# A change to a kernel

A Trainium2 kernel in Tile for eight cores. Each change is traced through the code before it is run; then its result is given, and at the end why.

## The reference

~~~python
import math, functools
import jax, jax.numpy as jnp
from jax import lax
import numpy as np
D_MODEL = 4096
BATCH = 1
SEQ = 256
DEPTH = 1
CHUNK = 64
LEFT_CHUNKS = 8
BAND = LEFT_CHUNKS + 1
ATT_WIDTH = D_MODEL // 2
CONV_WIDTH = D_MODEL - ATT_WIDTH
N_HEADS = 16
HEAD_DIM = ATT_WIDTH // N_HEADS
MAX_REL = 256
CONV_K = 31
PLE_DIM = 256
EPS = 1e-6
NEG_INF = -1e30
IN_COLS = 4 * ATT_WIDTH + 3 * CONV_WIDTH
kernel_name = "hymba_chunked_attn_conformer_conv_block"
def rms_norm(x, g):
    xf = x.astype(jnp.float32)
    y = xf * lax.rsqrt(jnp.mean(xf * xf, axis=-1, keepdims=True) + EPS)
    return (y * g.astype(jnp.float32)).astype(x.dtype)
def layer_norm(x, g, b):
    xf = x.astype(jnp.float32)
    mu = jnp.mean(xf, axis=-1, keepdims=True)
    xc = xf - mu
    var = jnp.mean(xc * xc, axis=-1, keepdims=True)
    y = xc * lax.rsqrt(var + EPS) * g.astype(jnp.float32) + b.astype(jnp.float32)
    return y.astype(x.dtype)
def rel_bias(table):
    i = np.arange(CHUNK)[:, None, None]
    j = np.arange(BAND)[None, :, None]
    k = np.arange(CHUNK)[None, None, :]
    dist = (LEFT_CHUNKS - j) * CHUNK + i - k
    idx = np.clip(dist, -MAX_REL, MAX_REL) + MAX_REL
    return table[:, idx].astype(jnp.float32)
def chunked_attention(q, k, v, table):
    B, T, H, Dh = q.shape
    NC = T // CHUNK
    qc = (q * (Dh ** -0.5)).reshape(B, NC, CHUNK, H, Dh)
    pad = ((0, 0), (LEFT_CHUNKS * CHUNK, 0), (0, 0), (0, 0))
    kc = jnp.pad(k, pad).reshape(B, NC + LEFT_CHUNKS, CHUNK, H, Dh)
    vc = jnp.pad(v, pad).reshape(B, NC + LEFT_CHUNKS, CHUNK, H, Dh)
    s = jnp.stack(
        [jnp.einsum('bcqhd,bckhd->bhcqk', qc, kc[:, j:j + NC],
                    preferred_element_type=jnp.float32) for j in range(BAND)],
        axis=4)
    s = s + rel_bias(table)[None, :, None]
    valid = (np.arange(NC)[:, None] - LEFT_CHUNKS + np.arange(BAND)[None, :]) >= 0
    s = jnp.where(valid[None, None, :, None, :, None], s, NEG_INF)
    pr = jax.nn.softmax(s.reshape(B, H, NC, CHUNK, BAND * CHUNK), axis=-1)
    pr = pr.reshape(B, H, NC, CHUNK, BAND, CHUNK).astype(v.dtype)
    o = functools.reduce(
        lambda acc, t: acc + t,
        [jnp.einsum('bhcqk,bckhd->bcqhd', pr[:, :, :, :, j], vc[:, j:j + NC]) for j in range(BAND)])
    return o.reshape(B, T, H * Dh)
def conv_module(a, g, w_dw, b_dw, ln_g, ln_b, w_pw, b_pw):
    u = a * jax.nn.sigmoid(g)
    u = jnp.pad(u, ((0, 0), (CONV_K - 1, 0), (0, 0)))
    u = lax.conv_general_dilated(
        u, w_dw[:, None, :], window_strides=(1,), padding='VALID',
        dimension_numbers=('NWC', 'WIO', 'NWC'),
        feature_group_count=CONV_WIDTH) + b_dw
    u = jax.nn.silu(layer_norm(u, ln_g, ln_b))
    return u @ w_pw + b_pw
def setup_float32(seed: int = 0) -> dict:
    key = jax.random.key(0)
    ks = jax.random.split(key, 20)
    n = jax.random.normal
    f = jnp.float32
    return {
        "x": n(ks[0], (BATCH, SEQ, D_MODEL), f),
        "p": n(ks[1], (DEPTH, BATCH, SEQ, PLE_DIM), f),
        "norm_in_g": 1.0 + 0.05 * n(ks[2], (DEPTH, D_MODEL), f),
        "w_in": n(ks[3], (DEPTH, D_MODEL, IN_COLS), f) * D_MODEL ** -0.5,
        "rel_table": 0.1 * n(ks[4], (DEPTH, N_HEADS, 2 * MAX_REL + 1), f),
        "w_dw": n(ks[5], (DEPTH, CONV_K, CONV_WIDTH), f) * CONV_K ** -0.5,
        "b_dw": 0.02 * n(ks[6], (DEPTH, CONV_WIDTH), f),
        "conv_ln_g": 1.0 + 0.05 * n(ks[7], (DEPTH, CONV_WIDTH), f),
        "conv_ln_b": 0.02 * n(ks[8], (DEPTH, CONV_WIDTH), f),
        "w_pw": n(ks[9], (DEPTH, CONV_WIDTH, CONV_WIDTH), f) * CONV_WIDTH ** -0.5,
        "b_pw": 0.02 * n(ks[10], (DEPTH, CONV_WIDTH), f),
        "attn_out_g": 1.0 + 0.05 * n(ks[11], (DEPTH, ATT_WIDTH), f),
        "conv_out_g": 1.0 + 0.05 * n(ks[12], (DEPTH, CONV_WIDTH), f),
        "w_out": n(ks[13], (DEPTH, D_MODEL, D_MODEL), f) * D_MODEL ** -0.5,
        "ple_norm_g": 1.0 + 0.05 * n(ks[14], (DEPTH, D_MODEL), f),
        "w_ple_gate": n(ks[15], (DEPTH, D_MODEL, D_MODEL), f) * D_MODEL ** -0.5,
        "b_ple_gate": 0.02 * n(ks[16], (DEPTH, D_MODEL), f),
        "w_ple": n(ks[17], (DEPTH, PLE_DIM, D_MODEL), f) * PLE_DIM ** -0.5,
        "final_g": 1.0 + 0.05 * n(ks[18], (D_MODEL,), f),
    }
def reference_float32(x, p, norm_in_g, w_in, rel_table, w_dw, b_dw, conv_ln_g, conv_ln_b,
              w_pw, b_pw, attn_out_g, conv_out_g, w_out, ple_norm_g, w_ple_gate,
              b_ple_gate, w_ple, final_g):
    B, T, _ = x.shape
    h = x
    for i in range(DEPTH):
        xn = rms_norm(h, norm_in_g[i])
        proj = xn @ w_in[i]
        q, k, v, z_a, a_c, g_c, z_c = jnp.split(
            proj, np.cumsum([ATT_WIDTH] * 4 + [CONV_WIDTH] * 2)[:6].tolist(), axis=-1)
        shp = (B, T, N_HEADS, HEAD_DIM)
        y_a = chunked_attention(q.reshape(shp), k.reshape(shp), v.reshape(shp), rel_table[i])
        y_a = rms_norm(y_a, attn_out_g[i]) * jax.nn.silu(z_a)
        y_c = conv_module(a_c, g_c, w_dw[i], b_dw[i], conv_ln_g[i], conv_ln_b[i], w_pw[i], b_pw[i])
        y_c = rms_norm(y_c, conv_out_g[i]) * jax.nn.silu(z_c)
        h = h + jnp.concatenate([y_a, y_c], axis=-1) @ w_out[i]
        gate = jax.nn.sigmoid(rms_norm(h, ple_norm_g[i]) @ w_ple_gate[i] + b_ple_gate[i])
        h = h + gate * (p[i] @ w_ple[i])
    return rms_norm(h, final_g)
_drawn_inputs = setup_float32
def setup_float32(seed=0):
    import zlib
    import numpy as np
    out = dict(_drawn_inputs(seed))
    spreads = {}
    factors = {'b_dw': 3.814,
     'conv_ln_g': 2.827,
     'conv_ln_b': 8.0,
     'b_pw': 5.087,
     'attn_out_g': 3.434,
     'conv_out_g': 3.451,
     'ple_norm_g': 27.21,
     'b_ple_gate': 64.0}
    for name, (base, spread) in spreads.items():
        noise = np.random.default_rng([zlib.crc32(name.encode()), seed]).standard_normal(out[name].shape)
        drawn = base * np.exp(spread * noise) if base else spread * noise
        out[name] = __import__('jax').numpy.asarray(drawn.astype(out[name].dtype))
    for name, factor in factors.items():
        out[name] = (out[name] * factor).astype(out[name].dtype)
    return out
def setup_inputs():
    return {k: jnp.asarray(v).astype(jnp.bfloat16) for k, v in setup_float32(0).items()}
def reference(**inputs):
    out = reference_float32(**{k: v.astype(jnp.float32) for k, v in inputs.items()})
    return jax.tree.map(lambda v: v.astype(jnp.bfloat16), out)
~~~

## The kernel

This version passes the check below. Parts that the changes do not touch are left out, as marked.

~~~python
import concourse.bass as bass
import concourse.tile as tile
from concourse import mybir
from concourse.kernels.custom_comms.operand import DstId, remote_transfer
from concourse.libnrt import PhysicalAddress, get_dma_mask_from_physical, logical_to_physical_core_id
from concourse.masks import make_identity
BF = mybir.dt.bfloat16
F32 = mybir.dt.float32
AF = mybir.ActivationFunctionType
ALU = mybir.AluOpType
AX = mybir.AxisListType
ENG = mybir.EngineType
CORES = ("core_a", "core_b", "hbm")
EPS = 1e-6
NEG = -1e30
def input_shard_spec():
    return {
        "rel_table": (None, CORES, None),
        "w_dw": (None, None, CORES),
        "b_dw": (None, CORES),
        "conv_ln_g": (None, CORES),
        "conv_ln_b": (None, CORES),
# ... lines 23 to 33 left out
def kernel(tc: tile.TileContext, ins: dict, outs: list) -> None:
    nc = tc.nc
    out = outs[0]
    with (
        tc.sbuf_pool(name="const", bufs=1) as cp,
        tc.sbuf_pool(name="wgt", bufs=1) as wp,
        tc.sbuf_pool(name="work", bufs=1) as sb,
        tc.psum_pool(name="ps", bufs=1) as pp,
    ):
        _body(tc, nc, ins, out, cp, wp, sb, pp)
def _body(tc, nc, ins, out, cp, wp, sb, pp):
    x = ins["x"][0]
    w_in = ins["w_in"][0]
    def ct(shape, dt, name):
        return cp.tile(shape, dt, name=name, tag=name)
    def wt(shape, dt, name, tag=None, bufs=1):
        return sb.tile(shape, dt, name=name, tag=tag or name, bufs=bufs)
    def acc(name):
        return pp.tile([128, 512], F32, name=name, tag="acc", bufs=5)
    def trp(shape, dt, name):
        return pp.tile(shape, dt, name=name, tag="tr", bufs=3)
    def wchunk(shape, name):
        return wp.tile(shape, BF, name=name, tag="w", bufs=19)
# ... lines 57 to 59 left out
    ya_full = ct([128, 8, 520], BF, "ya_all")
    ya_all = ya_full[:, :, 0:516]
    yc_full = ct([128, 8, 520], BF, "yc_all")
    yc_all = yc_full[:, :, 0:516]
# ... lines 64 to 66 left out
    h_all = [s_full, h1_all]
    o_all = [ya_full[:], yc_full[:]]
    with (
        tc.manual_schedule(engines={ENG.PE, ENG.SP, ENG.DVE, ENG.Activation, ENG.Pool}),
        tc.collective(
            replica_groups=[list(range(8))],
            shared_outs=[t[:] for t in (xr, st_all, s_full, ya_full, yc_full, h1_all)],
            sems=10,
        ) as cc,
    ):
        def exchange(i, dst, src):
            inc = cc.remote_dma_broadcast_einops(
                dst[:].bitcast(mybir.dt.uint16) if dst.dtype == BF else dst[:], src[:].bitcast(mybir.dt.uint16) if src.dtype == BF else src[:], remote_sem=cc.sems[i], repeat="R p f -> S p R f"
            )
            cc.wait_inc(cc.sems[i], inc, acquire=[dst[:]])
        vec0 = ct([20, 128], BF, "vec0")
        warm = ct([128, 512], BF, "warm")
        nc.vector.memset(warm[:], 0.0)
        wps = acc("warm_ps")
        def warm_up(n):
            for _ in range(n):
                nc.tensor.matmul(wps[:], lhsT=warm[:, 0:128], rhs=warm[:], start=True, stop=True)
# ... lines 89 to 92 left out
        def load_x(ci):
            xc = wt([128, 2, 512], BF, f"xs{ci}", "xs", 5)
            cols = slice(ci * 512, ci * 512 + 512) if ci < 2 else bass.ds(own0 + (ci - 2) * 512, 512)
            (nc.scalar if ci < 2 else nc.sync).dma_start(out=xc[:], in_=x[:, cols].rearrange("(t p) k -> p t k", p=128))
            if ci == 0:
                nc.scalar.dma_start(out=vec0[0:8, :], in_=ins["norm_in_g"][0, 0:1024].rearrange("(a b) -> a b", b=128))
            xs.append(xc)
        def rows_of(ci):
            return ci * 512 if ci < 2 else own0 + (ci - 2) * 512 if ci < 5 else oth0 + (ci - 5) * 512
        def w_rows(ci, n, col):
            r = rows_of(ci)
            return w_in[slice(r, r + n) if ci < 2 else bass.ds(r, n), bass.ds(pid * 256 + col, 256)].rearrange("(c p) n -> p c n", p=128)
        def gate_dma(dma, behind):
            if behind is not None:
                tc.add_manual_dep(dma.ins, behind.ins.name, mybir.DependencyInfo(mybir.DependencyClass.Sync, mybir.DependencyReason.DATA),
                                  reason="the exchange goes first")
        def load_wa(ci, behind=None):
            wc = wchunk([128, 4, 512], f"wa{ci}")
            for g in range(2):
                if ci == 0:
                    for c in (2 * g, 2 * g + 1):
                        rows = w_in[c * 128:(c + 1) * 128, bass.ds(pid * 256 + 8192, 256)]
                        rows = bass.AP(rows.tensor, rows.offset, [rows.ap[0], [2048, 2], [1, 256]])
                        nc.sync.dma_start(out=wc[:, c, :].rearrange("p (g n) -> p g n", n=256), in_=rows)
                    continue
                if ci != 5:
                    gate_dma(nc.sync.dma_start(out=wc[:, :, g * 256:(g + 1) * 256], in_=w_rows(ci, 512, 8192 + 2048 * g)), None if g else behind)
            wa.append(wc)
            if ci == 5:
                load_wa5(0)
        def load_wa5(half, behind=None):
            for g in range(2):
                rows = w_in[bass.ds(rows_of(5) + half * 256, 256), bass.ds(pid * 256 + 8192 + 2048 * g, 256)]
                gate_dma(nc.sync.dma_start(out=wa[5][:, 2 * half:2 * half + 2, g * 256:(g + 1) * 256], in_=rows.rearrange("(c p) n -> p c n", p=128)),
                         None if g else behind)
        load_x(0)
        load_x(1)
        tanh0 = ct([128, 1], F32, "tanh0")
        nc.scalar.activation(tanh0[:], warm[:, 0:1], AF.Tanh)
        pid = nc.sync.partition_id()
        half = pid % 2
        own0 = half * 1536 + 1024
        oth0 = half * (-1536) + 2560
        for ci in range(5):
            if ci > 1:
                load_x(ci)
            if ci != 2:
                load_wa(ci if ci < 2 else ci - 1)
            if ci == 1:
                nc.sync.dma_start(out=vec0[8:20, :], in_=ins["norm_in_g"][0, bass.ds(own0, 1536)].rearrange("(a b) -> a b", b=128))
        load_wa(4)
        load_wa(5)
        omsg = [ct([128, 520], BF, f"omsg{t}") for t in range(2)]
        for m in omsg:
            nc.gpsimd.memset(m[:, 516:518].bitcast(F32), 0.0)
            nc.gpsimd.memset(m[:, 518:520].bitcast(F32), 4096 * EPS / 8)
        antid = ct([128, 128], BF, "antid")
        nc.gpsimd.memset(antid[:], 0.0)
        nc.gpsimd.affine_select(out=antid[:], in_=antid[:], compare_op=ALU.not_equal, fill=1.0,
                                base=-127, pattern=[[1, 128]], channel_multiplier=1)
        for t in (ya_full, yc_full):
            nc.gpsimd.memset(t[:, :, 516:520], 0.0)
        onesb = ct([128, 1], BF, "onesb")
        nc.vector.memset(onesb[:], 1.0)
        mhalf = ct([128, 2], F32, "mhalf")
        nc.vector.memset(mhalf[:], -0.5)
        vec1 = ct([78, 128], BF, "vec1")
        nc.gpsimd.dma_start(out=vec1[0:62, :], in_=ins["w_dw"][0].rearrange("k (j p) -> (k j) p", p=128))
        row = 62
        vrow = {}
        for nm in ("b_dw", "conv_ln_g", "conv_ln_b", "b_pw", "attn_out_g", "conv_out_g", "ple_norm_g"):
            n = ins[nm].shape[1] // 128
            nc.gpsimd.dma_start(out=vec1[row:row + n, :], in_=ins[nm][0].rearrange("(a b) -> a b", b=128))
            vrow[nm] = row
            row += n
        def load_in(name, base, behind=None, cs=range(4), tiles=None):
            tiles = [] if tiles is None else tiles
            for c in cs:
                t = wchunk([128, 8, 256], f"{name}{c}")
                for lo, ci in ((0, 4), (4, 5)) if c == 2 else ((0, 2 * c),):
                    n = 4 if c == 2 else 8
                    gate_dma(nc.sync.dma_start(out=t[:, lo:lo + n, :], in_=w_rows(ci, n * 128, base)), behind if c == cs[0] and lo == 0 else None)
                tiles.append(t)
            return lambda kt: tiles[kt // 8][:, kt % 8, :]
        def load_512(name, w, cs, behind=None):
            for c in cs:
                t = wchunk([128, 4, 512], f"{name}{c}")
                gate_dma(nc.sync.dma_start(out=t[:], in_=w[c * 512:(c + 1) * 512, :].rearrange("(c p) n -> p c n", p=128)), behind if c == cs[0] else None)
                big[name].append(t)
        def load_gate(side, cs, behind=None):
            for c in cs:
                if side == 0:
                    big["wg"].append(wchunk([128, 4, 512], f"wg{c}"))
                cols = slice(side * 256, side * 256 + 256)
                gate_dma(nc.sync.dma_start(out=big["wg"][c][:, :, cols], in_=ins["w_ple_gate"][0, c * 512:(c + 1) * 512, cols].rearrange("(c p) n -> p c n", p=128)),
                         behind if c == cs[0] else None)
        big = {"wo": [], "wg": []}
        wo = lambda kt: big["wo"][kt // 4][:, kt % 4, :]
# ... lines 191 to 196 left out
        gin = ct([128, 20], F32, "gin")
        def load_gin(lo, n):
            gin_ps = trp([128, 20], BF, f"gin_ps{lo}")
            nc.tensor.transpose(gin_ps[:, 0:lo + n], vec0[0:lo + n, :], ident[0:lo + n, 0:lo + n])
            nc.vector.tensor_copy(gin[:, lo:lo + n], gin_ps[:, lo:lo + n])
        def chip_of(arm):
            me = arm.logical % 8
            return me, [logical_to_physical_core_id(arm.logical - me + r, arm.node_id_4 & 1, trn_type="TRN2") for r in range(8)]
        def send_pair():
            u16 = mybir.dt.uint16
            for arm in tc.SwitchCoreId([ENG.Pool], n=256):
                me, chip = chip_of(arm)
                to = PhysicalAddress.from_phys(chip[me ^ 1])
                mask = get_dma_mask_from_physical(chip[me], chip[me ^ 1])
                assert mask == 0xffff
                cc.remote_dma_fused([remote_transfer(
                    dst_ids=[DstId(rid=to.rid, pnc=to.pnc)], dma_engine_mask=mask,
                    remote_sem=cc.sems[9].sem, src=xo[:].bitcast(u16), dst=xr[:].bitcast(u16))])
            cc.wait_inc(cc.sems[9], 16, acquire=[xr[:]])
        def xpose(kt):
            ci, q = kt // 4, kt % 4
            if kt in (0, 8):
                load_gin(kt, 12 if kt else 8)
            tp = trp([128, 256], BF, f"xtp{kt}")
            for t in range(2):
                nc.tensor.transpose(tp[:, t * 128:(t + 1) * 128], xs[ci][:, t, q * 128:(q + 1) * 128], ident[:])
            to = xT[kt][:] if kt < 8 else xT[kt]
            if kt % 2 and kt < 8:
                nc.scalar.activation(to, tp[:], AF.Copy, scale=gin[:, kt:kt + 1])
            else:
                nc.vector.tensor_scalar(out=to, in0=tp[:], scalar1=gin[:, kt:kt + 1], scalar2=None, op0=ALU.mult)
        def squares(ci):
            dst, at = (ssq, ci) if ci < 2 else (ssq_own, ci - 2)
            for t in range(2):
                jk = wt([128, 512], BF, f"sqj{ci}_{t}", "sqj", 2)
                nc.scalar.activation(jk[:], xs[ci][:, t, :], AF.Square, accum_out=dst[:, t, at:at + 1])
        def rsqrt_cols(name, ssum, n, width=2):
            ms = wt([128, width], F32, name + "_ms")
            nc.vector.tensor_scalar(out=ms[:], in0=ssum, scalar1=1.0 / n, scalar2=EPS, op0=ALU.mult, op1=ALU.add)
            r = wt([128, width], F32, name)
            nc.gpsimd.tensor_tensor(out=r[:], in0=ms[:], in1=mhalf[:, 0:width], op=ALU.pow)
            return r
        def bcast_prep(name, r, w):
            r2 = wt([128, 2, w], BF, name + "_2")
            nc.vector.tensor_copy(r2[:, 0, :], r[:])
            nc.vector.tensor_tensor(out=r2[:, 1, :], in0=r[:], in1=r2[:, 0, :], op=ALU.subtract)
            wide = wt([128, 2 * w, 128], BF, name + "_w")
            nc.vector.tensor_copy(wide[:], r2[:].rearrange("p a b -> p (a b)").unsqueeze(2).broadcast_to([128, 2 * w, 128]))
            return wide
        def bcast_rows(ps, wide, w):
            for i in range(w):
                for part in range(2):
                    nc.tensor.matmul(ps[:, i * 128:(i + 1) * 128], lhsT=wide[:, part * w + i, :], rhs=ident[:],
                                     start=(part == 0), stop=(part == 1))
        hank = [ct([128, 256], BF, f"hank{h}") for h in range(2)]
        p_sb = ct([128, 2, 256], BF, "p_sb")
        b_bc = ct([128, 512], BF, "b_bc")
        gf_bc = ct([128, 512], BF, "gf_bc")
        def load_small():
            for h in range(2):
                base = ins["rel_table"][0, h:h + 1, 129:385]
                ap = bass.AP(base.tensor, base.offset, [[1, 128], [1, 256]])
                nc.sync.dma_start(out=hank[h][:], in_=ap)
            nc.sync.dma_start(out=p_sb[:], in_=ins["p"][0, 0].rearrange("(t p) k -> p t k", p=128))
            nc.sync.dma_start(out=b_bc[:], in_=ins["b_ple_gate"][0:1, :].broadcast_to([128, 512]))
            nc.sync.dma_start(out=gf_bc[:], in_=ins["final_g"][:].unsqueeze(0).broadcast_to([128, 512]))
        w = {}
        XT = lambda k: xT[k][:] if k < 8 else xT[k]
        def break_loads():
            w["q"] = load_in("wq", 0)
            w["k"] = load_in("wk", 2048)
            w["v"] = load_in("wv", 4096)
            w["za"] = load_in("wza", 6144)
            load_small()
            w["zc0"] = wchunk([128, 8, 256], "wzc0")
            nc.sync.dma_start(out=w["zc0"][:, 0:4, :], in_=w_rows(0, 512, 12288))
        ag = [acc(f"ag{i}") for i in range(4)]
        def ag_mm(k):
            for i in range(4):
                nc.tensor.matmul(ag[i][:, 0:256], lhsT=wa[k // 4][:, k % 4, i * 128:(i + 1) * 128], rhs=XT(k),
                                 start=(k == 0), stop=(k == 31))
# ... lines 278 to 285 left out
        for kt in range(8, 20, 2):
# ... lines 287 to 290 left out
            if kt < 18:
                ag_mm(6 + (kt - 8) // 2)
        last = nc.vector.tensor_reduce(out=xo[:, 3072:3076].bitcast(F32), in_=ssq_own[:], axis=AX.X, op=ALU.add)
        send_pair()
        load_wa5(1, last)
        for ci in range(6, 8):
            load_wa(ci)
# ... lines 298 to 309 left out
        nc.tensor.transpose(vec_ps[:], vec1[:], ident[0:78, 0:78])
        vec = ct([128, 78], F32, "vec")
        nc.vector.tensor_copy(vec[:], vec_ps[:])
        hv = ct([128, 4], F32, "hv")
        r0 = vrow["conv_ln_g"]
        nc.vector.tensor_scalar(out=hv[:], in0=vec[:, r0:r0 + 4], scalar1=0.5, scalar2=None, op0=ALU.mult)
        def vcol(nm, j):
            return vec[:, vrow[nm] + j:vrow[nm] + j + 1]
        def proj_T(name, w, j, ps=None, kts=range(32)):
            ps = ps or acc(name)
            for kt in kts:
                nc.tensor.matmul(ps[:, 0:256], lhsT=w(kt)[:, j * 128:(j + 1) * 128], rhs=XT(kt), start=(kt == 0), stop=(kt == 31))
            return ps
        qT, kT, v = [], [], []
        q0 = proj_T("q0", wq, 0, kts=range(6))
# ... lines 325 to 328 left out
        upad = ct([128, 2, 286], F32, "upad")
        nc.gpsimd.memset(upad[:, :, 0:30], 0.0)
        for j in (1, 0):
            gh = wt([128, 256], F32, f"gh{j}", "f1", 5)
# ... lines 333 to 346 left out
        for i in range(16):
            for j, dst, ks in chains:
                if i < len(ks):
                    taps.append((j, dst, ks[i], i == 0))
        def run_taps(n):
            for j, dst, k, first in [taps.pop(0) for _ in range(min(n, len(taps)))]:
                src = upad[:, j, k:k + 256]
                w = vec[:, 2 * k + j:2 * k + j + 1]
                if k == 0:
                    nc.vector.tensor_scalar(out=dst, in0=src, scalar1=w, scalar2=vcol("b_dw", j), op0=ALU.mult, op1=ALU.add)
                elif first:
                    nc.vector.tensor_scalar(out=dst, in0=src, scalar1=w, scalar2=None, op0=ALU.mult)
                else:
                    nc.vector.scalar_tensor_tensor(out=dst, in0=src, scalar=w, in1=dst, op0=ALU.mult, op1=ALU.add)
        for k in range(11, 31):
            dst = cpool2 if k % 2 else cpool
            pr = dst if k < 13 else wt([128, 256], F32, f"pr{k}", "pr", 3)
            nc.scalar.activation(pr[:], upad[:, 1, k:k + 256], AF.Copy, scale=vec[:, 2 * k + 1:2 * k + 2])
            if k >= 13:
                nc.gpsimd.tensor_tensor(out=dst[:], in0=dst[:], in1=pr[:], op=ALU.add)
        nc.gpsimd.tensor_tensor(out=cpool[:], in0=cpool[:], in1=cpool2[:], op=ALU.add)
        run_taps(5)
        proj_T("q0", wq, 0, q0, range(6, 20))
        q1 = proj_T("q1", wq, 1, None, range(16))
        for j, (ps, kts) in enumerate(((q0, range(20, 32)), (q1, range(16, 32)))):
            proj_T(f"q{j}", wq, j, ps, kts)
            t = ct([128, 256], BF, f"qT{j}")
            nc.vector.scalar_tensor_tensor(out=t[:], in0=ps[:, 0:256], scalar=128 ** -0.5, in1=rb[:], op0=ALU.mult, op1=ALU.mult)
            qT.append(t)
            run_taps(11)
        for j in range(2):
            ps = proj_T(f"k{j}", wk, j)
            t = ct([128, 256], BF, f"kT{j}")
            nc.vector.tensor_tensor(out=t[:], in0=ps[:, 0:256], in1=rb[:], op=ALU.mult)
            kT.append(t)
            run_taps(11)
        run_taps(100)
        nc.gpsimd.tensor_tensor(out=cacc[:, 1, :], in0=cacc[:, 1, :], in1=cpool[:], op=ALU.add)
        nc.scalar.copy(ub[:, 1, :], cacc[:, 1, :])
        nc.scalar.activation(usq[:, 1, :], cacc[:, 1, :], AF.Square)
# ... lines 387 to 389 left out
        def v_mm(t, ps, kts):
            for kt in kts:
                nc.tensor.matmul(ps[:, 0:256], lhsT=XT(kt)[:, t * 128:(t + 1) * 128], rhs=wv(kt), start=(kt == 0), stop=(kt == 31))
        def v_out(t, ps):
            vt = ct([128, 256], BF, f"v{t}")
            nc.scalar.activation(vt[:], ps[:, 0:256], AF.Copy, scale=rx[:, t:t + 1])
            v.append(vt)
        vps = [acc("v0"), acc("v1")]
        v_mm(0, vps[0], range(32))
        v_mm(1, vps[1], range(19))
        st_ps = trp([128, 4], F32, "st_ps")
        for t in range(2):
            for i, src in enumerate((ub, usq)):
                for j in range(2):
                    nc.tensor.matmul(st_ps[:, 2 * i + t:2 * i + t + 1], lhsT=src[:, j, t * 128:(t + 1) * 128], rhs=onesb[:],
                                     start=(j == 0), stop=(j == 1))
        st = ct([128, 4], F32, "st")
        for h in range(2):
            nc.gpsimd.memset(hank[h][0:64, 0:64], NEG)
        stcopy = nc.vector.tensor_copy(st[:], st_ps[:])
        exchange(0, st_all, st)
        gate_dma(nc.sync.dma_start(out=w["zc0"][:, 4:8, :], in_=w_rows(1, 512, 12288)), stcopy)
        wzc = load_in("wzc", 12288, None, range(1, 4), [w["zc0"]])
        wpw_t = []
        wpw = lambda kt: wpw_t[kt // 8][:, kt % 8, :]
        for c in range(2):
            t = wchunk([128, 8, 256], f"wpw{c}")
            nc.sync.dma_start(out=t[:], in_=ins["w_pw"][0, c * 1024:(c + 1) * 1024, :].rearrange("(c p) n -> p c n", p=128))
            wpw_t.append(t)
        v_mm(1, vps[1], range(19, 32))
        v_out(0, vps[0])
# ... lines 421 to 438 left out
        rl = wt([128, 4], F32, "rl")
        nc.gpsimd.tensor_tensor(out=rl[:, 0:2], in0=ms[:], in1=mhalf[:, 0:2], op=ALU.pow)
        nc.vector.scalar_tensor_tensor(out=rl[:, 2:4], in0=mean[:], scalar=-1.0, in1=rl[:, 0:2], op0=ALU.mult, op1=ALU.mult)
        rows_l = bcast_prep("rbl", rl, 4)
# ... lines 443 to 462 left out
        def normalize():
            for h in range(2):
                for t in range(2):
                    n = 128 * (t + 1)
                    rs = wt([128, 1], F32, f"rs{h}{t}", "rs", 4)
                    nc.vector.reciprocal(rs[:], sms[h, t][:])
                    pn = wt([128, 256], BF, f"pn{h}{t}", "pn", 4)
                    nc.vector.tensor_scalar(out=pn[:, 0:n], in0=pes[h, t][:, 0:n], scalar1=rs[:], scalar2=None, op0=ALU.mult)
                    P[h, t] = pn
        def gated_z(name, w, j, g, between=None):
            if between is None:
                ps = proj_T(f"{name}{j}", w, j)
            else:
                ps = proj_T(f"{name}{j}", w, j, None, range(16))
                between()
# ... lines 478 to 482 left out
            zg = wt([128, 256], F32, f"{name}zg{j}", "f1", 5)
            nc.vector.tensor_scalar(out=zg[:], in0=zh[:], scalar1=vcol(g, j), scalar2=None, op0=ALU.mult)
            z = ct([128, 256], F32, f"{name}z{j}")
            nc.vector.scalar_tensor_tensor(out=z[:], in0=th[:], scalar=1.0, in1=zg[:], op0=ALU.add, op1=ALU.mult)
            return z
        def out_message(name, pairs, dst_all, slot, z, bias):
            msg = ct([128, 516], BF, f"msg_{name}")
            sq = wt([128, 512], BF, f"sq_{name}")
            for j, ps in enumerate(pairs):
                cs = slice(j * 256, (j + 1) * 256)
                if bias is None:
                    nc.scalar.activation(sq[:, cs], ps[:, 0:256], AF.Square)
                    nc.vector.tensor_tensor(out=msg[:, cs], in0=ps[:, 0:256], in1=z[j][:], op=ALU.mult)
                else:
                    nc.scalar.activation(sq[:, cs], ps[:, 0:256], AF.Square, bias=vcol(bias, j))
                    nc.vector.scalar_tensor_tensor(out=msg[:, cs], in0=ps[:, 0:256], scalar=vcol(bias, j), in1=z[j][:], op0=ALU.add, op1=ALU.mult)
            return msg, sq
        def send_message(name, msg, sq, dst_all, slot):
            sp = trp([128, 2], F32, f"sps_{name}")
            for t in range(2):
                for j in range(2):
                    nc.tensor.matmul(sp[:, t:t + 1], lhsT=sq[:, j * 256 + t * 128:j * 256 + (t + 1) * 128], rhs=onesb[:],
                                     start=(j == 0), stop=(j == 1))
            done = nc.vector.tensor_copy(msg[:, 512:516].bitcast(F32), sp[:])
            exchange(slot, dst_all, msg)
            return done
        def layer_norm():
            ln_ps = trp([128, 512], F32, "ln_ps")
# ... lines 511 to 526 left out
        PT = {}
        def transpose_P():
            for h in range(2):
                tp = trp([128, 384], BF, f"ptp{h}")
                nc.tensor.transpose(tp[:, 0:128], P[h, 0][:, 0:128], ident[:])
                nc.tensor.transpose(tp[:, 128:256], P[h, 1][:, 0:128], ident[:])
                nc.tensor.transpose(tp[:, 256:384], P[h, 1][:, 128:256], ident[:])
                t_ = wt([128, 384], BF, f"pt{h}", "pt", 2)
                nc.scalar.copy(t_[:], tp[:])
                PT[h] = t_
        za.append(gated_z("za", wza, 1, "attn_out_g"))
        transpose_P()
        O, am = [], []
        def attend():
            for h in range(2):
                ps = acc(f"o{h}")
                vh_ = [v[k][:, h * 128:(h + 1) * 128] for k in range(2)]
                nc.tensor.matmul(ps[:, 0:128], lhsT=vh_[0], rhs=PT[h][:, 0:128], start=True, stop=True)
                nc.tensor.matmul(ps[:, 128:256], lhsT=vh_[0], rhs=PT[h][:, 128:256], start=True, stop=False)
                nc.tensor.matmul(ps[:, 128:256], lhsT=vh_[1], rhs=PT[h][:, 256:384], start=False, stop=True)
                O.append(ps)
            am.extend(out_message("a", O, ya_all, 2, za, None))
        zc = [gated_z("zc", wzc, 0, "conv_out_g", attend)]
        amsg, asq = am
        adone = send_message("a", amsg, asq, ya_all, 2)
        load_512("wo", ins["w_out"][0], range(4, 6), behind=adone)
        xloc = ct([128, 2, 512], BF, "xloc")
        nc.sync.dma_start(out=xloc[:], in_=x[:, bass.ds(pid * 512, 512)].rearrange("(t p) k -> p t k", p=128))
        load_512("wo", ins["w_out"][0], range(6, 7))
        zc.append(gated_z("zc", wzc, 1, "conv_out_g"))
        C = []
        for j in range(2):
            ps = acc(f"pw{j}")
            for kt in range(16):
                nc.tensor.matmul(ps[:, 0:256], lhsT=wpw(kt)[:, j * 128:(j + 1) * 128], rhs=s_all[:, kt // 2, (kt % 2) * 256:(kt % 2 + 1) * 256],
                                 start=(kt == 0), stop=(kt == 15))
            C.append(ps)
        cmsg, csq = out_message("c", C, yc_all, 3, zc, "b_pw")
        def out_proj(name, src, t, k0, ps=None, kts=range(16)):
            ps = ps or acc(name)
            for kt in kts:
                o = (kt % 2) * 256 + t * 128
                nc.tensor.matmul(ps[:], lhsT=src[:, kt // 2, o:o + 128], rhs=wo(k0 + kt), start=(kt == 0), stop=(kt == 15))
            return ps
        def msg_rstd(name, src):
            s = wt([128, 2], F32, name + "_s")
            nc.vector.tensor_reduce(out=s[:], in_=src[:, :, 512:516].bitcast(F32).rearrange("p r c -> p c r"), axis=AX.X, op=ALU.add)
            return rsqrt_cols(name, s[:], 2048)
        ra = msg_rstd("ra", ya_all)
        PA0 = out_proj("pa0", ya_all, 0, 0, kts=range(4))
        cdone = send_message("c", cmsg, csq, yc_all, 3)
        load_512("wo", ins["w_out"][0], range(7, 8), behind=cdone)
        wple = ct([128, 2, 512], BF, "wple")
        nc.sync.dma_start(out=wple[:], in_=ins["w_ple"][0].rearrange("(c p) n -> p c n", p=128))
        load_gate(0, range(6))
        out_proj("pa0", ya_all, 0, 0, PA0, range(4, 16))
        PA1 = out_proj("pa1", ya_all, 1, 0, kts=range(8))
        rc = msg_rstd("rc", yc_all)
        hb, hmsg = [], []
        def h_first(t, PA):
            t1 = wt([128, 512], F32, f"h1_{t}", "big", 2)
            nc.vector.scalar_tensor_tensor(out=t1[:], in0=PA[:], scalar=ra[:, t:t + 1], in1=xloc[:, t, :], op0=ALU.mult, op1=ALU.add)
            return t1
        def h_second(t, PC, t1):
            b = ct([128, 512], BF, f"hb{t}")
            nc.vector.scalar_tensor_tensor(out=b[:], in0=PC[:], scalar=rc[:, t:t + 1], in1=t1[:], op0=ALU.mult, op1=ALU.add)
            hb.append(b)
            m = ct([128, 514], BF, f"hmsg{t}")
            jk = wt([128, 512], BF, f"hj{t}", "sqj", 2)
            nc.scalar.activation(jk[:], b[:], AF.Square, accum_out=m[:, 512:514].bitcast(F32))
            hmsg.append(m)
        def h_send(t):
            tp = trp([128, 512], BF, f"htp{t}")
            for j in range(4):
                cs = slice(j * 128, (j + 1) * 128)
                nc.tensor.transpose(tp[:, cs], hb[t][:, cs], ident[:])
            for j in range(4):
                cs = slice(j * 128, (j + 1) * 128)
                last = nc.vector.tensor_scalar(out=hmsg[t][:, cs], in0=tp[:, cs], scalar1=vcol("ple_norm_g", j), scalar2=None, op0=ALU.mult)
            exchange(4 + t, h_all[t], hmsg[t])
            return last
        t10 = h_first(0, PA0)
        PC0 = out_proj("pc0", yc_all, 0, 16)
        h_second(0, PC0, t10)
        out_proj("pa1", ya_all, 1, 0, PA1, range(8, 11))
        hdone = h_send(0)
        load_gate(0, range(6, 8), hdone)
        load_gate(1, range(2))
        out_proj("pa1", ya_all, 1, 0, PA1, range(11, 16))
        t11 = h_first(1, PA1)
        PC1 = out_proj("pc1", yc_all, 1, 16)
        h_second(1, PC1, t11)
        ple = []
        for t in range(2):
            ps = acc(f"ple{t}")
            for c in range(2):
                nc.tensor.matmul(ps[:], lhsT=pT[:, c * 256 + t * 128:c * 256 + (t + 1) * 128], rhs=wple[:, c, :], start=(c == 0), stop=(c == 1))
            e = ct([128, 512], F32, f"ple{t}")
            nc.scalar.activation(e[:], ps[:], AF.Copy, scale=0.5)
            ple.append(e)
        def gate_mm(t, cs, ps, kts):
            for kt in kts:
                j = kt % 4
                nc.tensor.matmul(ps[:, 0:cs.stop - cs.start], lhsT=h_all[t][:, kt // 4, j * 128:(j + 1) * 128], rhs=wg(kt)[:, cs],
                                 start=(kt == 0), stop=(kt == 31))
        def rh_of(t):
            s = wt([128, 1], F32, f"rh{t}_s")
            nc.vector.tensor_reduce(out=s[:], in_=h_all[t][:, :, 512:514].bitcast(F32).rearrange("p r c -> p c r"), axis=AX.X, op=ALU.add)
            return rsqrt_cols(f"rh{t}", s[:], 4096, 1)
        cols = [[slice(0, 256), slice(256, 512)], [slice(0, 128), slice(128, 384), slice(384, 512)]]
        def gate(t, c, ps, rh):
            cs = cols[t][c]
            w = cs.stop - cs.start
            n = f"{t}{c}"
            gp = wt([128, 256], F32, f"gp{n}", "f1", 5)
            nc.vector.scalar_tensor_tensor(out=gp[:, 0:w], in0=ps[:, 0:w], scalar=rh[:], in1=b_bc[:, cs], op0=ALU.mult, op1=ALU.add)
            th = wt([128, 256], F32, f"gt{n}", "th", 2)
            nc.scalar.activation(th[:, 0:w], gp[:, 0:w], AF.Tanh, scale=0.5)
            t2 = wt([128, 256], F32, f"t2{n}", "f1", 5)
            nc.vector.scalar_tensor_tensor(out=t2[:, 0:w], in0=th[:, 0:w], scalar=1.0, in1=ple[t][:, cs], op0=ALU.add, op1=ALU.mult)
            h2 = wt([128, 256], F32, f"h2{n}", "f1", 5)
            nc.vector.tensor_tensor(out=h2[:, 0:w], in0=t2[:, 0:w], in1=hb[t][:, cs], op=ALU.add)
            m = omsg[t]
            jk = wt([128, 512], BF, f"oj{n}", "sqj", 2)
            nc.scalar.activation(jk[:, 0:w], h2[:, 0:w], AF.Square, accum_out=m[:, 512 + 2 * c:514 + 2 * c].bitcast(F32))
            return nc.vector.scalar_tensor_tensor(out=m[:, cs], in0=h2[:, 0:w], scalar=64.0, in1=gf_bc[:, cs], op0=ALU.mult, op1=ALU.mult)
        def send_out(t, lo, hi, slot):
            dst, src = o_all[t].bitcast(mybir.dt.uint16), omsg[t][:].bitcast(mybir.dt.uint16)
            for arm in tc.SwitchCoreId([ENG.Pool], n=256):
                me, chip = chip_of(arm)
                to = PhysicalAddress.from_phys(chip[0])
                cc.remote_dma_fused([remote_transfer(
                    dst_ids=[DstId(rid=to.rid, pnc=to.pnc)], dma_engine_mask=get_dma_mask_from_physical(chip[me], chip[0]),
                    remote_sem=cc.sems[slot].sem, src=src[:, lo:hi], dst=dst[:, me, lo:hi])])
                if me == 0:
                    arrivals = sum(bin(get_dma_mask_from_physical(c, chip[0])).count("1") for c in chip)
                    cc.wait_inc(cc.sems[slot], arrivals, acquire=[o_all[t][:, :, lo:hi]])
        def final_rstd(t):
            s = wt([128, 1], F32, f"rf{t}_s")
            nc.vector.tensor_reduce(out=s[:], in_=o_all[t][:, :, 512:520].bitcast(F32), axis=AX.XY, op=ALU.add)
            r = wt([128, 1], F32, f"rf{t}")
            nc.gpsimd.tensor_tensor(out=r[:], in0=s[:], in1=mhalf[:, 0:1], op=ALU.pow)
            return r
        def final_store(t, rf, eng, r0, nr, behind=None):
            ob = wchunk([128, 4, 512], f"ob{t}_{r0}")
            dst, src = ob[:, 0:nr, :], o_all[t][:, r0:r0 + nr, 0:512]
            if eng == "a":
                nc.scalar.activation(dst, src, AF.Copy, scale=rf[:])
            else:
                (nc.vector if eng == "v" else nc.gpsimd).tensor_scalar(out=dst, in0=src, scalar1=rf[:], scalar2=None, op0=ALU.mult)
            gate_dma(nc.sync.dma_start(out=out[0, t * 128:(t + 1) * 128, r0 * 512:(r0 + nr) * 512], in_=dst), behind)
        G = {}
        def gate_block(t, c, kts=range(32)):
            if (t, c) not in G:
                G[t, c] = acc(f"g{t}{c}")
            gate_mm(t, cols[t][c], G[t, c], kts)
        gate_block(0, 0, range(4))
        hdone = h_send(1)
        load_gate(1, range(2, 8), hdone)
        rh0 = rh_of(0)
        gate_block(0, 0, range(4, 32))
        gate(0, 0, G[0, 0], rh0)
        rh1 = rh_of(1)
        gate_block(1, 0)
        gate(1, 0, G[1, 0], rh1)
        gate_block(0, 1)
        gate(0, 1, G[0, 1], rh0)
        send_out(0, 0, 520, 6)
        gate_block(1, 1)
        gate(1, 1, G[1, 1], rh1)
        send_out(1, 0, 384, 7)
        rf0 = final_rstd(0)
        gate_block(1, 2)
        final_store(0, rf0, "v", 0, 2)
        odone = gate(1, 2, G[1, 2], rh1)
        send_out(1, 384, 520, 8)
        final_store(0, rf0, "v", 2, 2, odone)
        final_store(0, rf0, "v", 4, 2)
        final_store(0, rf0, "a", 6, 2)
        rf1 = final_rstd(1)
        final_store(1, rf1, "v", 0, 1)
        final_store(1, rf1, "v", 1, 2)
        final_store(1, rf1, "a", 3, 2)
        final_store(1, rf1, "v", 5, 2)
        final_store(1, rf1, "v", 7, 1)
~~~

## The check

Each version is built for the chip and then run in the instruction-level simulator with its race detector on. The run must end, and the outputs must be finite and agree with the reference within bounds. A version can fail by a data race, a semaphore race, a deadlock, NaN or inf, wrong values, a read of memory that it has not written, or a refusal by the build. The simulator fills memory that was never written with NaN and refuses most reads of bytes that still belong to an earlier tile. Tile gives a tile its slot at its first write; tiles of one tag take their slots in the order in which the code first writes them, while other ready work may be reordered; a deadlock over slots is found when the kernel is built. The race detector takes semaphore waits and drains, with what follows from them, as order. Queue order serves between TensorE's matmuls and transposes, except in the row-tile case below; on another engine it does not order a compute instruction's write after an earlier compute instruction's read, whatever the distance. It also counts as data races, when nothing orders them, two engines on one PSUM bank and 32-partition quadrant, reads included; two matmuls from different row tiles of one tiling mode into one bank and quadrant; and two Pool instructions in which different Q7 cores both read or both write the same 16 partitions, the cores being counted from each operand's start partition. A wait on an engine's compute instruction covers its earlier compute instructions. Most reads of SBUF or PSUM bytes last written under another tensor's name are refused, padding included.

## Change 1, to the kernel above

~~~diff
--- before.py
+++ after.py
@@ -600,29 +600,35 @@
             for j in range(4):
                 cs = slice(j * 128, (j + 1) * 128)
                 nc.tensor.transpose(tp[:, cs], hb[t][:, cs], ident[:])
-            for j in range(4):
+            r0 = vrow["ple_norm_g"]
+            last = nc.vector.tensor_tensor(out=hmsg[t][:, 0:256].rearrange("p (j n) -> p j n", n=128), in0=tp[:, 0:256].rearrange("p (j n) -> p j n", n=128),
+                                           in1=vec[:, r0:r0 + 2].unsqueeze(2).broadcast_to([128, 2, 128]), op=ALU.mult)
+            for j in range(2, 4):
                 cs = slice(j * 128, (j + 1) * 128)
-                last = nc.vector.tensor_scalar(out=hmsg[t][:, cs], in0=tp[:, cs], scalar1=vcol("ple_norm_g", j), scalar2=None, op0=ALU.mult)
+                nc.scalar.activation(hmsg[t][:, cs], tp[:, cs], AF.Copy, scale=vcol("ple_norm_g", j))
             exchange(4 + t, h_all[t], hmsg[t])
             return last
         t10 = h_first(0, PA0)
         PC0 = out_proj("pc0", yc_all, 0, 16)
         h_second(0, PC0, t10)
-        out_proj("pa1", ya_all, 1, 0, PA1, range(8, 11))
+        out_proj("pa1", ya_all, 1, 0, PA1, range(8, 13))
         hdone = h_send(0)
         load_gate(0, range(6, 8), hdone)
         load_gate(1, range(2))
-        out_proj("pa1", ya_all, 1, 0, PA1, range(11, 16))
+        out_proj("pa1", ya_all, 1, 0, PA1, range(13, 16))
         t11 = h_first(1, PA1)
         PC1 = out_proj("pc1", yc_all, 1, 16)
         h_second(1, PC1, t11)
-        ple = []
+        ple, ple_ps = [], []
         for t in range(2):
             ps = acc(f"ple{t}")
             for c in range(2):
                 nc.tensor.matmul(ps[:], lhsT=pT[:, c * 256 + t * 128:c * 256 + (t + 1) * 128], rhs=wple[:, c, :], start=(c == 0), stop=(c == 1))
+            ple_ps.append(ps)
+        hdone = h_send(1)
+        for t in range(2):
             e = ct([128, 512], F32, f"ple{t}")
-            nc.scalar.activation(e[:], ps[:], AF.Copy, scale=0.5)
+            nc.scalar.activation(e[:], ple_ps[t][:], AF.Copy, scale=0.5)
             ple.append(e)
         def gate_mm(t, cs, ps, kts):
             for kt in kts:
@@ -634,32 +640,40 @@
             nc.vector.tensor_reduce(out=s[:], in_=h_all[t][:, :, 512:514].bitcast(F32).rearrange("p r c -> p c r"), axis=AX.X, op=ALU.add)
             return rsqrt_cols(f"rh{t}", s[:], 4096, 1)
         cols = [[slice(0, 256), slice(256, 512)], [slice(0, 128), slice(128, 384), slice(384, 512)]]
-        def gate(t, c, ps, rh):
+        def gate_steps(t, c, ps, rh):
             cs = cols[t][c]
             w = cs.stop - cs.start
             n = f"{t}{c}"
+            m = omsg[t]
             gp = wt([128, 256], F32, f"gp{n}", "f1", 5)
             nc.vector.scalar_tensor_tensor(out=gp[:, 0:w], in0=ps[:, 0:w], scalar=rh[:], in1=b_bc[:, cs], op0=ALU.mult, op1=ALU.add)
             th = wt([128, 256], F32, f"gt{n}", "th", 2)
             nc.scalar.activation(th[:, 0:w], gp[:, 0:w], AF.Tanh, scale=0.5)
+            yield
             t2 = wt([128, 256], F32, f"t2{n}", "f1", 5)
             nc.vector.scalar_tensor_tensor(out=t2[:, 0:w], in0=th[:, 0:w], scalar=1.0, in1=ple[t][:, cs], op0=ALU.add, op1=ALU.mult)
             h2 = wt([128, 256], F32, f"h2{n}", "f1", 5)
             nc.vector.tensor_tensor(out=h2[:, 0:w], in0=t2[:, 0:w], in1=hb[t][:, cs], op=ALU.add)
-            m = omsg[t]
+            yield
             jk = wt([128, 512], BF, f"oj{n}", "sqj", 2)
             nc.scalar.activation(jk[:, 0:w], h2[:, 0:w], AF.Square, accum_out=m[:, 512 + 2 * c:514 + 2 * c].bitcast(F32))
-            return nc.vector.scalar_tensor_tensor(out=m[:, cs], in0=h2[:, 0:w], scalar=64.0, in1=gf_bc[:, cs], op0=ALU.mult, op1=ALU.mult)
+            yield
+            nc.vector.scalar_tensor_tensor(out=m[:, cs], in0=h2[:, 0:w], scalar=64.0, in1=gf_bc[:, cs], op0=ALU.mult, op1=ALU.mult)
+        def gate(t, c, ps, rh):
+            for _ in gate_steps(t, c, ps, rh):
+                pass
         def send_out(t, lo, hi, slot):
             dst, src = o_all[t].bitcast(mybir.dt.uint16), omsg[t][:].bitcast(mybir.dt.uint16)
             for arm in tc.SwitchCoreId([ENG.Pool], n=256):
                 me, chip = chip_of(arm)
                 to = PhysicalAddress.from_phys(chip[0])
-                cc.remote_dma_fused([remote_transfer(
-                    dst_ids=[DstId(rid=to.rid, pnc=to.pnc)], dma_engine_mask=get_dma_mask_from_physical(chip[me], chip[0]),
-                    remote_sem=cc.sems[slot].sem, src=src[:, lo:hi], dst=dst[:, me, lo:hi])])
-                if me == 0:
-                    arrivals = sum(bin(get_dma_mask_from_physical(c, chip[0])).count("1") for c in chip)
+                if me:
+                    cc.remote_dma_fused([remote_transfer(
+                        dst_ids=[DstId(rid=to.rid, pnc=to.pnc)], dma_engine_mask=get_dma_mask_from_physical(chip[me], chip[0]),
+                        remote_sem=cc.sems[slot].sem, src=src[:, lo:hi], dst=dst[:, me, lo:hi])])
+                else:
+                    nc.gpsimd.tensor_copy(o_all[t][:, 0, lo:hi], omsg[t][:, lo:hi])
+                    arrivals = sum(bin(get_dma_mask_from_physical(c, chip[0])).count("1") for c in chip[1:])
                     cc.wait_inc(cc.sems[slot], arrivals, acquire=[o_all[t][:, :, lo:hi]])
         def final_rstd(t):
             s = wt([128, 1], F32, f"rf{t}_s")
@@ -667,42 +681,48 @@
             r = wt([128, 1], F32, f"rf{t}")
             nc.gpsimd.tensor_tensor(out=r[:], in0=s[:], in1=mhalf[:, 0:1], op=ALU.pow)
             return r
-        def final_store(t, rf, eng, r0, nr, behind=None):
+        def final_store(t, rf, eng, r0, nr):
             ob = wchunk([128, 4, 512], f"ob{t}_{r0}")
             dst, src = ob[:, 0:nr, :], o_all[t][:, r0:r0 + nr, 0:512]
             if eng == "a":
                 nc.scalar.activation(dst, src, AF.Copy, scale=rf[:])
             else:
                 (nc.vector if eng == "v" else nc.gpsimd).tensor_scalar(out=dst, in0=src, scalar1=rf[:], scalar2=None, op0=ALU.mult)
-            gate_dma(nc.sync.dma_start(out=out[0, t * 128:(t + 1) * 128, r0 * 512:(r0 + nr) * 512], in_=dst), behind)
+            nc.sync.dma_start(out=out[0, t * 128:(t + 1) * 128, r0 * 512:(r0 + nr) * 512], in_=dst, cond=(pid == 0))
         G = {}
         def gate_block(t, c, kts=range(32)):
             if (t, c) not in G:
                 G[t, c] = acc(f"g{t}{c}")
             gate_mm(t, cols[t][c], G[t, c], kts)
-        gate_block(0, 0, range(4))
-        hdone = h_send(1)
         load_gate(1, range(2, 8), hdone)
         rh0 = rh_of(0)
-        gate_block(0, 0, range(4, 32))
+        gate_block(0, 0)
         gate(0, 0, G[0, 0], rh0)
         rh1 = rh_of(1)
+        gate_block(0, 1, range(8))
         gate_block(1, 0)
         gate(1, 0, G[1, 0], rh1)
-        gate_block(0, 1)
+        gate_block(0, 1, range(8, 32))
         gate(0, 1, G[0, 1], rh0)
         send_out(0, 0, 520, 6)
         gate_block(1, 1)
-        gate(1, 1, G[1, 1], rh1)
+        b11 = gate_steps(1, 1, G[1, 1], rh1)
+        next(b11)
+        rf0 = final_rstd(0)
+        next(b11)
+        final_store(0, rf0, "a", 0, 2)
+        next(b11)
+        next(b11, None)
         send_out(1, 0, 384, 7)
-        rf0 = final_rstd(0)
         gate_block(1, 2)
-        final_store(0, rf0, "v", 0, 2)
-        odone = gate(1, 2, G[1, 2], rh1)
+        b12 = gate_steps(1, 2, G[1, 2], rh1)
+        next(b12)
+        final_store(0, rf0, "v", 2, 2)
+        for _ in b12:
+            pass
         send_out(1, 384, 520, 8)
-        final_store(0, rf0, "v", 2, 2, odone)
         final_store(0, rf0, "v", 4, 2)
-        final_store(0, rf0, "a", 6, 2)
+        final_store(0, rf0, "v", 6, 2)
         rf1 = final_rstd(1)
         final_store(1, rf1, "v", 0, 1)
         final_store(1, rf1, "v", 1, 2)
~~~

### Trace

1. Hunks in order.
 - `h_send`: one DVE `tensor_tensor` on `tp[:, 0:256]`, two ACT copies on `tp[:, 256:512]`; one "tr" bank, `hmsg[t]`.
 - PA1's k ranges become 8–12 and 13–15. `h_send(1)` moves ahead of the two `ple` evacuations; "acc" banks.
 - `gate` becomes the generator `gate_steps`; tags "f1", "th", "sqj".
 - `send_out`: core 0 stops sending to itself, runs a Pool `tensor_copy` from `omsg` to `o_all[t][:, 0, lo:hi]`, and counts arrivals over `chip[1:]`; sems 6, 7, 8.
 - `final_store`: store with `cond=(pid == 0)`, no gate.
 - Tail: `gate_block(0, 1)` is split 8/24, `b11` and `b12` are stepped, stores are reordered; tag "w".

2. `h_send` operands. `vec[:, r0:r0 + 2].unsqueeze(2).broadcast_to([128, 2, 128])` gives column r0 to j=0 and r0+1 to j=1, as `vcol` did. Only `in0` is in PSUM, `in1` is SBUF fp32, and the output is bf16 SBUF: legal. For j=2 and 3 the ACT writes `hmsg[t]` columns 256:384 and 384:512. With the Square's accumulator at 512:514, all 514 columns are written before `exchange`.

3. Can DVE and ACT read one PSUM bank at once? `tp` is [128, 512] bf16, 1 KiB, so both halves share a bank, and the Trainium skill's PSUM page counts read against read as a collision. Both accesses name the same tile `tp`, and Tile serialises any same-bank pair of two engines within a tensor. That dependency closes it. `last` is the DVE instruction only, but it merely gates weight loads; `exchange` reads `hmsg[t]` itself, so it waits for ACT too.

4. PSUM slots. First writes in "acc" run pa0, pa1, pc0, pc1, ple0, ple1, g00, g01, g10, g11, g12. With five slots ple1 takes pa0's (read by `h_first(0)`), g00 pc0's, g01 pa1's, g10 pc1's, g11 ple0's and g12 ple1's. Each previous owner is read by DVE or ACT earlier in code order: ple0 and ple1 by `nc.scalar.activation(e[:], ple_ps[t][:], ...)`, which follows `h_send(1)`. ACT's only new wait before that is PE's htp1 transposes, and PE issues those before g00. No cycle. g01's first eight steps have `start` at kt=0 and its bank is untouched by g10, so the interrupted accumulation holds. PA1 covers 0–7, 8–12, 13–15 exactly once.

5. Weights for the early part of g01: kt 0–7 uses `wg` chunks 0 and 1, columns 256:512, loaded by `load_gate(1, range(2))`. The remainder come from `load_gate(1, range(2, 8), hdone)` with `hdone` from `h_send(1)`, issued before g00. The gate makes SP wait on DVE work whose inputs do not depend on those loads.

6. Generators. First `next(b11)` does gp and th; second t2 and h2; third Square; fourth, with default None, the final multiply and stop. All of it precedes `send_out(1, 0, 384, 7)`. The "f1" rotation is three tiles per gate over five slots; gp12 takes a slot whose last user, from two gates back, has been read. `rf0` in the middle makes core 0's DVE wait for sem 6, but the other cores' sends on sem 6 come from earlier code and do not depend on core 0's later work. Pool order is send_out(0), rf0's pow, send_out(1): consistent on each engine.

7. Arrivals. Seven remote cores each add the bit count of their mask; core 0 waits for the sum over `chip[1:]`. The removed self-send took its own increments away from both sides, so the counts agree.

8. Is core 0's row 0 ordered before `final_rstd`? The copy is a Pool instruction just ahead of the wait that acquires `o_all[t][:, :, lo:hi]`, which overlaps it. A wait on an engine's compute instruction covers its earlier compute instructions, and the DVE reader waits through that region. Earlier PE reads of `ya_full` and `yc_full` are tracked under the same tensor. Remote rows 1–7 are disjoint from row 0.

9. What values does the copy carry? `omsg` columns 512:518 hold fp32 sums from `accum_out=m[:, 512 + 2 * c:514 + 2 * c].bitcast(F32)`, viewed as bf16 pairs. The old path used `omsg[t][:].bitcast(mybir.dt.uint16)`, and the remote path still does; `exchange` likewise casts bf16 messages to uint16. The new line is `nc.gpsimd.tensor_copy(o_all[t][:, 0, lo:hi], omsg[t][:, lo:hi])`, with bf16 on both sides. So these halves are taken as bf16 numbers.

10. Do such halves include NaN patterns? The high half is an ordinary positive number. The low half is 16 low mantissa bits of a sum of 128 or 256 squares, practically arbitrary; its bf16 exponent field is all ones once in 256. Per launch: t=0 gives two sums × 128 partitions, t=1 three × 128, so 640 low halves and about 2.5 NaN or inf patterns expected; the chance of none is about 8 percent. The EPS word, 5.12e-4 = 0x3A0637BD, has low half 0x37BD, finite, and the zero word is harmless. In final values the harm would be slight: a changed payload moves one of eight cores' sums by under one percent. But a bf16 NaN does pass through an instruction as data, on the way to the output.

11. `final_store`: `ob` tiles keep their order in "w" and DRAM regions stay disjoint. Cores 1–7 held no valid output before, since only core 0 receives the messages. `pid` is SP's value and the DMA is on SP. How `cond` is lowered is not shown.

12. Weighing. Banks, slots, semaphores and ordering close. The remaining fault is step 9's bf16 copy of fp32 bits, which very probably meets NaN patterns on core 0. Whether the finiteness check looks at that copy decides it; the consistent uint16 casts around every other move of mixed messages suggest that it does. The forecast is a NaN on the way, with a pass as the alternative.

Verdict before the run: it produces NaN or inf (chance of passing: 45 in 100).

### Result

The version produced NaN or inf.

~~~text
concourse.bass_interp.WorkerFailure: Worker process crashed during simulation: 1 (exit code 1)
Worker 1 raised bass_rust.NonfiniteError: omsg1_169 has 4 nan elements, 0.022977941176470586%
~~~

## Trying a fix

Step 9, with step 10's estimate, found this fault. The percentage makes 4 elements of 17408, which is 128 × 136: `omsg1` columns 384:520, read by the bf16 `tensor_copy` of `send_out(1, 384, 520, 8)`. The repair here is to copy the same bits as uint16, in both operands.

~~~diff
--- before.py
+++ after.py
@@ -673,5 +673,5 @@
                         remote_sem=cc.sems[slot].sem, src=src[:, lo:hi], dst=dst[:, me, lo:hi])])
                 else:
-                    nc.gpsimd.tensor_copy(o_all[t][:, 0, lo:hi], omsg[t][:, lo:hi])
+                    nc.gpsimd.tensor_copy(dst[:, me, lo:hi], src[:, lo:hi])
                     arrivals = sum(bin(get_dma_mask_from_physical(c, chip[0])).count("1") for c in chip[1:])
                     cc.wait_inc(cc.sems[slot], arrivals, acquire=[o_all[t][:, :, lo:hi]])
~~~

`dst` and `src` are the uint16 views that the sends use, and `me` is 0 in this arm. Every uint16 value is exact in fp32, so the halves arrive unchanged and none is taken as a NaN. Ranges, slots and counts stay as they were. What the first fault may have hidden is the order between this copy and the later readers of row 0 through `wait_inc`, and the conditional store. Neither looks wrong, so a pass is the likelier end. Chance of passing: 80 in 100.

The patched version passed the check.

The pass confirms that the bf16 view of this one copy raised the error. The order of the copy against readers of row 0 and the `cond` store ran only as part of the whole, and the patched version was not run on a chip. The patch cures the mislabelled type, adds no order and gives up nothing of the change. No printed line shows another such place: `exchange`, `send_pair` and the remote sends use uint16 views.

## Why change 1 failed

A buffer that mixes bf16 values with fp32 words has no single floating dtype, so in this check a copy of it needs a view in which no half of an fp32 word reads as a NaN. As the Trainium skill's page on VectorE notes for its ALU, and its GPSIMD page says that ordinary elementwise work there is in fp32 too, an integer below 2^24 is exact, which covers uint16. Before the change, core 0's part also went by a remote transfer of uint16 views.

On a chip the bytes are ordinary halves of finite sums, so only the checker objects; whether Pool keeps a bf16 NaN's bits is not run.

The trace in hindsight. Steps 9 and 10 decided it: the bf16 view of fp32 sums, then the NaN count.

Step 8 is false in "a Pool instruction just ahead of the wait": by default `cc.wait_inc` executes nothing and holds no engine. The later read is held by the acquired count, and by Tile's dependency on the copy's write to `o_all`.

Step 4 is too narrow in "ACT's only new wait before that is PE's htp1 transposes": the ACT copies of `h_send(0)` also wait for the htp0 transposes, and by step 3 the copies of both calls are ordered against the DVE read of their bank. All of these stand before g00 in the code, so its conclusion holds.

Step 12 left open whether the finiteness check looks at that copy; the result and the repair settle that it does. Banks, slots, arrivals and the `cond` store, whose lowering step 11 could not see, stand unchanged in the patched version, which passed.

To carry over. When a local engine copy replaces a raw transfer of a buffer that mixes bf16 data with bitcast fp32 words, check that the copy uses the same integer view as the transfer did, since a bf16 read of fp32 low halves can show NaN.
